# A change to a kernel

A Trainium2 kernel in Tile. Each change is traced through the code before it is run; then its result is given, and at the end why.

## The inputs

From the reference program:

~~~python
D_MODEL = 1024
BATCH = 1
SEQ = 256
DEPTH = 1
GRID_W = 64
CTX_LEN = 256
N_HEADS = 8
HEAD_DIM = 64
ATT_W = N_HEADS * HEAD_DIM
WIN_H = 8
WIN_W = 16
POOL_WINDOWS = (2, 4, 8, 16)
POOL_GROUPS = 4
POOL_DIM = 128
POOL_W = POOL_GROUPS * POOL_DIM
PROJ_W = 3 * ATT_W + POOL_W + 2 * D_MODEL
SPLIT_POINTS = (ATT_W, 2 * ATT_W, 3 * ATT_W, 3 * ATT_W + POOL_W, 3 * ATT_W + POOL_W + D_MODEL)
N_GROUPS = 4
EXPERTS_PER_GROUP = 8
N_EXPERTS = N_GROUPS * EXPERTS_PER_GROUP
TOP_K_EXPERT = 2
D_EXPERT = 512
N_MOD = 6
DEEPNORM_ALPHA = (2.0 * DEPTH) ** 0.25
DEEPNORM_BETA = (8.0 * DEPTH) ** -0.25
LN_EPS = 1e-5
NEG_INF = -1e30
kernel_name = "hybrid_natten_pool_hmoe_dit"
~~~

The reference program's inputs, by name, type and shape:

~~~text
x: float32 [1, 256, 1024]
c: float32 [1, 1024]
ctx: float32 [1, 256, 1024]
c_ctx: float32 [1024]
ln_in_g: float32 [1024]
ln_in_b: float32 [1024]
w_mod: float32 [1, 1024, 6144]
b_mod: float32 [1, 6144]
w_in: float32 [1, 1024, 4096]
rpb: float32 [1, 8, 15, 31]
w_pool_grp: float32 [1, 4, 128, 128]
pool_scale: float32 [1, 512]
w_attn_proj: float32 [1, 512, 1024]
w_pool_proj: float32 [1, 512, 1024]
w_out: float32 [1, 1024, 1024]
ln1_g: float32 [1, 1024]
ln1_b: float32 [1, 1024]
w_router_group: float32 [1, 1024, 4]
b_router_group: float32 [1, 4]
w_router_expert: float32 [1, 1024, 32]
b_router_expert: float32 [1, 32]
w_expert_gate: float32 [1, 32, 1024, 512]
w_expert_up: float32 [1, 32, 1024, 512]
w_expert_down: float32 [1, 32, 512, 1024]
ln2_g: float32 [1, 1024]
ln2_b: float32 [1, 1024]
~~~

## The kernel

This version passes the check below. Parts that the changes do not touch are left out, as marked.

~~~python
from contextlib import ExitStack
import concourse.bass as bass
import concourse.tile as tile
from concourse import mybir
from concourse.bass import ds
from concourse._compat import with_exitstack
F32 = mybir.dt.float32
F32R = mybir.dt.float32r
BF = mybir.dt.bfloat16
I32 = mybir.dt.int32
AF = mybir.ActivationFunctionType
OP = mybir.AluOpType
AX = mybir.AxisListType
PSUM = bass.MemoryType.PSUM
D = 1024
KD = 8
T = 256
H = 8
NE = 32
FE = 512
CAP = 64
OV = 25
EG = 2
ALPHA = 2.0 ** 0.25
EPS = 1e-5
NEG = -1e30
WINS = (2, 4, 8, 16)
PIECES = (slice(0, 512), slice(512, 768), slice(768, 1024))
@with_exitstack
def block_kernel(ctx, tc, x, cx, cols, rows, gate_bias, bands, w_mod, w_in, bias, w_grp, w_attn, w_pool, w_out,
                 w_rg, w_re, b_r, w_gate, w_up, w_down, out):
    nc = tc.nc
    P = 128
    keep = ctx.enter_context(tc.tile_pool(name="keep", bufs=1))
    longs = ExitStack()
    N = longs.enter_context(tc.tile_pool(name="N", bufs=1))
    ring = ctx.enter_context(tc.tile_pool(name="ring", bufs=8, side="right"))
    ps = ctx.enter_context(tc.tile_pool(name="ps", bufs=1, space=PSUM))
    V = nc.vector
    def acc(name):
        return ps.tile([P, 512], F32, tag="acc", bufs=4, name=name)
    def two(name):
        return ps.tile([P, 512], F32, tag="two", bufs=2, name=name)
    def tmpb(name):
        return ps.tile([P, 512], F32, tag="tmp", bufs=2, name=name)
    def big(shape, name):
        return ring.tile(shape, F32, tag="big", name=name)
    def split(hi, lo, src, low=None):
        nc.scalar.copy(hi, src)
        (low or V).tensor_sub(lo, src, hi.bitcast(F32))
    def mm3(o, ws, i0, ms, j0, start, stop):
        for n, (a, b) in enumerate(((0, 0), (0, 1), (1, 0))):
            nc.tensor.matmul(o, lhsT=ws[a][i0], rhs=ms[b][j0], start=start and n == 0, stop=stop and n == 2,
                             skip_group_check=True)
    def flat(t):
        return t.rearrange("p a b -> p (a b)")
    ALL = slice(None)
    colt = keep.tile([P, 84], F32, name="colt")
    nc.sync.dma_start(colt, cols)
    G_IN, B_IN, B_SH, B_SC, C_LAT, C_CTX, L1G, L1B, B_SH2, B_SC2, P_SC = range(0, 88, 8)
    ident = keep.tile([P, P], F32, name="ident")
    nc.gpsimd.memset(ident, 1.0)
    nc.gpsimd.affine_select(ident, ident, pattern=[[1, P]], compare_op=OP.is_equal, fill=0.0, base=0,
                            channel_multiplier=-1)
    epst = keep.tile([P, 1], F32, name="epst")
    nc.gpsimd.memset(epst, EPS)
    selc = N.tile([P, 2], F32, name="selc")
    nc.gpsimd.tensor_add(selc, ident[:, 0:2], ident[:, 32:34])
    nc.gpsimd.tensor_add(selc, selc, ident[:, 64:66])
    nc.gpsimd.tensor_add(selc, selc, ident[:, 96:98])
    ones = N.tile([P, P], F32, name="ones")
    nc.gpsimd.memset(ones, 1.0)
    onesb = N.tile([P, P], BF, name="onesb")
    nc.gpsimd.memset(onesb, 1.0)
    before = N.tile([P, P], BF, name="before")
    nc.gpsimd.affine_select(before, onesb, pattern=[[1, P]], compare_op=OP.is_gt, fill=0.0, base=0,
                            channel_multiplier=-1)
    iota = keep.tile([P, CAP], F32, name="iota")
    nc.gpsimd.iota(iota, pattern=[[1, CAP]], base=0, channel_multiplier=0, allow_small_or_imprecise_dtypes=True)
    zeros = N.tile([P, 256], F32, name="zeros")
    nc.gpsimd.memset(zeros, 0.0)
    rev = N.tile([P, NE], F32, name="rev")
    nc.gpsimd.iota(rev, pattern=[[-1, NE]], base=NE, channel_multiplier=0, allow_small_or_imprecise_dtypes=True)
    hrow = [N.tile([P, D], F32, name=f"hrow{i}") for i in range(2)]
    g2b = keep.tile([P, D], F32, name="g2b")
    sil = N.tile([P, KD, 32], F32, name="sil")
    kv = keep.tile([P, 8, 512], F32, tag="k16", name="kv")
    kT, vr = kv[:, 0:4, :], kv[:, 4:8, :]
    xbs = ExitStack()
    XB = xbs.enter_context(tc.tile_pool(name="XB", bufs=2))
    wss = ExitStack()
    W = wss.enter_context(tc.tile_pool(name="W", bufs=4))
    xas = ExitStack()
    XA = xas.enter_context(tc.tile_pool(name="XA", bufs=2))
    gts = ExitStack()
    G = gts.enter_context(tc.tile_pool(name="G", bufs=1))
    atts = ExitStack()
    Q = atts.enter_context(tc.tile_pool(name="Q", bufs=1))
    S1 = atts.enter_context(tc.tile_pool(name="S1", bufs=2))
    ctxs = ExitStack()
    C = ctxs.enter_context(tc.tile_pool(name="C", bufs=2))
    def x4(X, name, dt=F32):
        return X.tile([P, D], dt, tag="x4", bufs=2, name=name)
    def moments(src, name):
        st = keep.tile([P, 2, 6], F32, tag="st", bufs=2, name=name + "st")
        for i in range(2):
            V.bn_stats(st[:, i, :], src[i])
        mv = keep.tile([P, 4], F32, tag="mv", bufs=4, name=name + "mv")
        V.bn_aggr(mv[:, 0:2], flat(st))
        nc.scalar.activation(mv[:, 2:3], mv[:, 1:2], AF.Sqrt, bias=epst, scale=1.0)
        V.reciprocal(mv[:, 3:4], mv[:, 2:3])
        return mv
    def halves(t):
        return [t[:, 512 * j:512 * j + 512] for j in range(2)]
# ... lines 115 to 118 left out
    mu4 = N.tile([P, 4], F32, name="mu4")
# ... lines 120 to 124 left out
    def load_mod(k):
        wms[k] = big([P, KD, 2, P], f"wm{k}")
        for s in range(2):
            nc.sync.dma_start(wms[k][:, :, s, :], w_mod_k[:, :, D * s + P * k:D * s + P * k + P])
    def load_qk(k):
        if k % 2 == 0:
            wqs[k] = wqs[k + 1] = big([P, 2, D], f"wq{k}")
        nc.sync.dma_start(wqs[k][:, k % 2, :], w_in_k[:, k, 0:D])
# ... lines 133 to 139 left out
    def normalise(i):
        mv = moments(halves(xn[i]), f"x{i}")
        if i % 2:
            V.tensor_scalar(xn[i], xn[i], mv[:, 0:1], mv[:, 3:4], op0=OP.subtract, op1=OP.mult)
        else:
            V.scalar_tensor_tensor(mv[:, 2:3], mv[:, 0:1], -1.0, mv[:, 3:4], op0=OP.mult, op1=OP.mult)
            nc.scalar.activation(xn[i], xn[i], AF.Identity, bias=mv[:, 2:3], scale=mv[:, 3:4])
    def wsplit(src, name, low=None):
        hi = W.tile([P, 512], F32R, tag="whi", name=name + "h")
        lo = W.tile([P, 512], F32R, tag="wlo", name=name + "l")
        split(hi, lo, src, low)
        return hi, lo
    hL = G.tile([P, 2, KD, 256], F32R, name="hL")
    hC = C.tile([P, 2, KD, 256], F32R, bufs=1, name="hC")
# ... lines 154 to 156 left out
    bst = Q.tile([P, H, 6, 64], F32, name="bst")
    qT = Q.tile([P, 4, 256], F32, name="qT")
    def modulation(k):
# ... lines 160 to 168 left out
        pms = C.tile([P, 2, P], F32, tag="pms", name=f"pms{k}")
# ... lines 170 to 172 left out
        mc = C.tile([P, 2, 2], F32, tag="mc", name=f"mc{k}")
        V.tensor_scalar(mc[:, 0], pm[:, 256:258], colt[:, B_SH + k:B_SH + k + 1], None, op0=OP.add)
        V.tensor_scalar(mc[:, 1], pm[:, 258:260], colt[:, B_SC + k:B_SC + k + 1], 1.0, op0=OP.add, op1=OP.add)
        sc = C.tile([P, 2, 2], F32, tag="sc", name=f"sc{k}")
# ... lines 177 to 180 left out
    def modulate(k, sc, js):
        pt = tmpb(f"pt{k}{js[0]}")
        hm = C.tile([P, 512], F32, tag="hm", name=f"hm{k}{js[0]}")
        for i in range(2 * js[0], 2 * js[-1] + 2):
            nc.tensor.transpose(pt[:, P * i:P * i + P], xn[i][:, P * k:P * k + P], ident)
        for j in js:
            hs = slice(256 * j, 256 * j + 256)
            V.tensor_scalar(hm[:, hs], pt[:, hs], sc[:, 1, j:j + 1], sc[:, 0, j:j + 1], op0=OP.mult, op1=OP.add)
            split(hTs[j][0][:, k, :], hTs[j][1][:, k, :], hm[:, hs])
    def queries_keys(k):
        ws = wsplit(wqs[k][:, k % 2, 0:512], f"wqs{k}")
        for m in range(4):
            mm3(qa[m // 2][:, 256 * (m % 2):256 * (m % 2) + 256], ws, (ALL, slice(P * m, P * m + P)),
                hTs[0], (ALL, k), k == 0 and m % 2 == 0, k == 7)
        ws = wsplit(wqs[k][:, k % 2, 512:1024], f"wks{k}")
        for m in range(4):
            for j in range(2):
                mm3(ka[m][:, 256 * j:256 * j + 256], ws, (ALL, slice(P * m, P * m + P)), hTs[j], (ALL, k),
                    k == 0 and j == 0, k == 7)
# ... lines 200 to 218 left out
        nc.gpsimd.affine_select(v, v, pattern=[[0, 48], [1, 48]], compare_op=OP.is_ge, fill=NEG, base=8,
                                channel_multiplier=-1)
        v = b[:, :, :, 16:64].rearrange("p h j c -> p (h j) c")
        nc.gpsimd.affine_select(v, v, pattern=[[0, 48], [-1, 48]], compare_op=OP.is_ge, fill=NEG, base=7 - 16,
                                channel_multiplier=1)
    gin, bin_ = (N.tile([P, D], F32, tag=f"bc{i}", name=f"gb{i}") for i in range(2))
# ... lines 225 to 229 left out
    G2c = keep.tile([P, KD], F32, name="G2c")
    B2c = keep.tile([P, KD], F32, name="B2c")
    shc = N.tile([P, KD], F32, name="shc")
    scc = N.tile([P, KD], F32, name="scc")
    gbias = N.tile([P, 2, 256], F32, name="gbias")
# ... lines 235 to 237 left out
    def mod_sum(n, E=V):
        wm = big([P, KD, 256], f"wr{n}")
        nc.sync.dma_start(wm, w_mod_k[:, :, 2048 + 256 * n:2304 + 256 * n])
        ms = N.tile([P, 256], F32, tag="ms", bufs=2, name=f"ms{n}")
# ... lines 242 to 254 left out
    def mod_use():
# ... lines 256 to 267 left out
        c = slice(2 * (n % 4), 2 * (n % 4) + 2)
        def cc(base):
            return colt[:, base + 2 * (n % 4):base + 2 * (n % 4) + 2]
        if n // 4 == 1:
# ... lines 272 to 277 left out
    def scores(n):
# ... lines 279 to 282 left out
        sb = S1.tile([P, 512], F32, tag="sb", bufs=4, name=f"sb{n}")
        mx = S1.tile([P, 8], F32, tag="mx", bufs=6, name=f"mx{n}")
# ... lines 285 to 288 left out
        nc.scalar.activation(sb, sb, AF.Exp, bias=mx[:, 2:3], scale=1.0, accum_out=mx[:, 3:4])
# ... lines 290 to 292 left out
    def turn_p(n):
        sb = sbs.pop(n)
        pt = tmpb(f"ptt{n}")
        for j in range(4):
            nc.tensor.transpose(pt[:, P * j:P * j + P], sb[:, P * j:P * j + P], ident)
        t = S.tile([P, 4, P], F32, tag="pT", bufs=4, name=f"pT{n}")
        nc.scalar.copy(flat(t), pt)
        pTs[n] = t
# ... lines 301 to 303 left out
    g1b = N.tile([P, D], F32, tag="bc0", name="g1b")
# ... lines 305 to 320 left out
    S = scrs.enter_context(tc.tile_pool(name="S", bufs=2))
    yaT = [x4(XA, f"yaT{i}", F32R).rearrange("p (k t) -> p k t", k=4) for i in range(2)]
    pTs = {}
    for i in range(16):
# ... lines 325 to 330 left out
        tt, m = i // 8, i % 8 // 2
        ts = slice(P * tt, P * tt + P)
        if m == 0:
            mod_use()
        if m == 1:
            mod_sum(4 + tt, nc.gpsimd)
        po = tmpb(f"po{tt}{m}")
        for j in range(4):
            for r in range(2):
                nc.tensor.matmul(po[64 * r:64 * r + 64, 0:P],
                                 lhsT=vr[:, j, 128 * m + 64 * r:128 * m + 64 * r + 64], rhs=pTs[i - 1 + r][:, j, :],
                                 start=j == 0, stop=j == 3)
        split(yaT[0][:, m, ts], yaT[1][:, m, ts], po[:, 0:P])
    scrs.close()
    atts.close()
    B = gts.enter_context(tc.tile_pool(name="B", bufs=1))
    ring2 = ctx.enter_context(tc.tile_pool(name="ring2", bufs=4, side="right"))
    wpa = keep.tile([P, 4, D], F32, tag="k16", name="wpa")
    band = big([P, 4, 2, 256], "band")
    nc.sync.dma_start(band, bands)
    ur = B.tile([P, 2, 512], F32, name="ur")
    ua = [two(f"ua{i}") for i in range(2)]
    for k in range(KD):
        if k % 4 == 0:
            wu = big([P, 4, 512], f"wu{k}")
            nc.sync.dma_start(wu, w_in_k[:, k:k + 4, 1536:2048])
        mod_use()
        if k in (1, 4):
            mod_sum(6 + k // 4)
        ws = wsplit(wu[:, k % 4, :], f"wus{k}")
        for i in range(2):
            mm3(ua[i], hTs[0], (ALL, k, slice(P * i, P * i + P)), ws, (ALL, ALL), k == 0, k == 7)
    for i in range(2):
        nc.scalar.copy(ur[:, i, :], ua[i])
    wgt = B.tile([P, 4, P], F32, name="wgt")
    nc.sync.dma_start(wgt, w_grp.rearrange("g i o -> i g o"))
    ypT = [x4(XB, f"ypT{i}", F32R).rearrange("p (k t) -> p k t", k=4) for i in range(2)]
    for g in range(4):
        pp = tmpb(f"pp{g}")
        for i in range(2):
            nc.tensor.matmul(pp[:, 0:256], lhsT=ur[:, i, P * g:P * g + P], rhs=band[:, g, i, :], start=i == 0,
                             stop=i == 1)
        pd = B.tile([P, 256], F32, tag="pd", bufs=2, name=f"pd{g}")
        nc.scalar.copy(pd, pp[:, 0:256])
        pq = tmpb(f"pq{g}")
        nc.tensor.matmul(pq[:, 0:256], lhsT=wgt[:, g, :], rhs=pd, start=True, stop=True)
        py = B.tile([P, 256], F32, tag="pd", bufs=2, name=f"py{g}")
        nc.scalar.activation(py, pq[:, 0:256], AF.Copy, scale=colt[:, P_SC + g:P_SC + g + 1])
        split(ypT[0][:, g, :], ypT[1][:, g, :], py)
    sg = [ring2.tile([P, KD, 256], F32, tag="big2", name=f"sg{b}") for b in range(2)]
    for b in range(2):
        ga = [acc(f"ga{b}{i}") for i in range(4)]
        for k in range(KD):
            if k % 2 == 0:
                wg = big([P, 2, D], f"wg{b}{k}")
                nc.sync.dma_start(wg, w_in_k[:, k:k + 2, 2048 + D * b:2048 + D * b + D])
            for j in range(2):
                ws = wsplit(wg[:, k % 2, 512 * j:512 * j + 512], f"wgs{b}{k}{j}", nc.gpsimd if j > b else V)
                for m in range(4):
                    mm3(ga[2 * j + m // 2][:, 256 * (m % 2):256 * (m % 2) + 256], ws,
                        (ALL, slice(P * m, P * m + P)), hTs[0], (ALL, k), k == 0 and m % 2 == 0, k == 7)
            mod_use()
            if k in ((0, 2, 4, 6), (2, 5))[b]:
                mod_sum(8 + k // 2 if b == 0 else 12 + k // 4)
        for i in range(4):
            nc.scalar.activation(flat(sg[b][:, 2 * i:2 * i + 2, :]), ga[i], AF.Sigmoid)
    gts.close()
    ring3 = ctx.enter_context(tc.tile_pool(name="ring3", bufs=3, side="right"))
    for b, w in enumerate((w_attn, w_pool)):
        wk = w.rearrange("(k p) f -> p k f", p=P)
        pj = [acc(f"pj{b}{i}") for i in range(4)]
        for k in range(4):
            if k % 2 == 0:
                wp = big([P, 2, D], f"wp{b}{k}") if b else wpa[:, k:k + 2, :]
                nc.sync.dma_start(wp, wk[:, k:k + 2, :])
            for j in range(2):
                ws = wsplit(wp[:, k % 2, 512 * j:512 * j + 512], f"wps{b}{k}{j}")
                for m in range(4):
                    mm3(pj[2 * j + m // 2][:, 256 * (m % 2):256 * (m % 2) + 256], ws,
                        (ALL, slice(P * m, P * m + P)), (yaT, ypT)[b], (ALL, k),
                        k == 0 and m % 2 == 0, k == 3)
            mod_use()
            if k == 1:
                mod_sum(14 + b)
        if b == 0:
            xas.close()
            ring5 = ctx.enter_context(tc.tile_pool(name="ring5", bufs=1, side="right"))
        if b == 1:
            mT = keep.tile([P, 2, KD, 256], F32R, tag="k16", name="mT")
        for i in range(4):
            s = flat(sg[b][:, 2 * i:2 * i + 2, :])
            V.tensor_mul(s, pj[i], s)
            if b == 1:
                o = flat(sg[0][:, 2 * i:2 * i + 2, :])
                nc.gpsimd.tensor_add(o, o, s)
                split(flat(mT[:, 0, 2 * i:2 * i + 2, :]), flat(mT[:, 1, 2 * i:2 * i + 2, :]), o)
    rw = N.tile([P, D], F32, tag="bc1", name="rw")
    wr, GW, BW = (rw[:, 288 * i:288 * i + 288].rearrange("p (k e) -> p k e", k=KD) for i in range(3))
    wr4 = wr.rearrange("p (a b) e -> p a b e", a=4)
    for w, e in ((w_rg, slice(0, 4)), (w_re, slice(4, 36))):
        for a in range(4):
            nc.sync.dma_start(wr4[:, a, :, e], w.rearrange("(a p b) e -> a p b e", a=4, b=2)[a])
    V.tensor_mul(GW, wr, G2c.unsqueeze(2).to_broadcast([P, KD, 36]))
    V.tensor_mul(BW, wr, B2c.unsqueeze(2).to_broadcast([P, KD, 36]))
    gb = N.tile([P, 72], F32, name="gb")
    for i, t in enumerate((GW, BW)):
        V.tensor_reduce(gb[:, 36 * i:36 * i + 36], t.rearrange("p k e -> p e k"), axis=AX.X, op=OP.add)
    brow = N.tile([1, 36], F32, name="brow")
    nc.sync.dma_start(brow, b_r)
    V.tensor_add(gb[0:1, 36:72], gb[0:1, 36:72], brow)
    pgb = tmpb("pgb")[:, 0:72]
    nc.tensor.matmul(pgb, lhsT=ones, rhs=gb, start=True, stop=True)
    gbs = N.tile([P, 72], F32, name="gbs")
    V.tensor_copy(gbs, pgb)
    w_out_k = w_out.rearrange("(k p) f -> p k f", p=P)
    pl = two("pl")
    rT = [x4(XB, f"rT{j}").rearrange("p (k t) -> p k t", k=4) for j in range(2)]
    lgT = N.tile([36, 256], F32, name="lgT")
    mT2 = (mT[:, 0], mT[:, 1])
    rst = [N.tile([P, 2, 6], F32, name=f"rst{i}") for i in range(2)]
    def logits(j, ts, k0):
        for k in range(4):
            nc.tensor.matmul(pl[0:36, ts], lhsT=GW[:, 4 * j + k, :], rhs=rT[j][:, k, ts], start=j == 0 and k == 0,
                             stop=j == 1 and k == 3, skip_group_check=True)
    for j in range(2):
        cs = slice(512 * j, 512 * j + 512)
        oa = [acc(f"oa{i}{j}") for i in range(2)]
        todo = []
        for k in range(KD):
            if k % 4 == 0:
                wo = big([P, 4, 512], f"wo{j}{k}")
                nc.sync.dma_start(wo, w_out_k[:, k:k + 4, cs])
            nc.gpsimd.tensor_mul(wo[:, k % 4, :], wo[:, k % 4, :], g1b[:, cs])
            ws = wsplit(wo[:, k % 4, :], f"wos{j}{k}")
            if k < 4:
                for i in range(2):
                    mm3(oa[i], mT2, (ALL, k, slice(P * i, P * i + P)), ws, (ALL, ALL), k == 0, False)
            else:
                todo.append((k, ws))
        for i in range(2):
            ts = slice(P * i, P * i + P)
            for k, ws in todo:
                mm3(oa[i], mT2, (ALL, k, ts), ws, (ALL, ALL), False, k == 7)
            h = hrow[i][:, cs]
            V.scalar_tensor_tensor(h, h, ALPHA, oa[i], op0=OP.mult, op1=OP.add)
            V.bn_stats(rst[i][:, j, :], h)
            pt = tmpb(f"pth{i}{j}")
            hv = h.rearrange("p (a q b) -> p a b q", a=2, b=2)
            for k in range(4):
                nc.tensor.transpose(pt[:, P * k:P * k + P], hv[:, k // 2, k % 2, :], ident)
            nc.scalar.copy(rT[j][:, :, ts], pt.rearrange("p (a b) -> p a b", a=4))
        if j == 0:
            logits(0, slice(0, 256), 0)
    wss.close()
    ring4 = ctx.enter_context(tc.tile_pool(name="ring4", bufs=2, side="right"))
    mvs = []
    for i in range(2):
        logits(1, slice(P * i, P * i + P), 4)
    xbs.close()
    ring6 = ctx.enter_context(tc.tile_pool(name="ring6", bufs=1, side="right"))
    lg = N.tile([P, 2, 36], F32, name="lg")
    hx = keep.tile([P, 2, 2, KD, P], F32R, tag="k16", name="hx")
    for i in range(2):
        mv = N.tile([P, 5], F32, name=f"rmv{i}")
        V.bn_aggr(mv[:, 0:2], flat(rst[i]))
        nc.scalar.activation(mv[:, 2:3], mv[:, 1:2], AF.Sqrt, bias=epst, scale=1.0)
        V.reciprocal(mv[:, 3:4], mv[:, 2:3])
        V.tensor_scalar(mv[:, 4:5], mv[:, 3:4], -1.0, None, op0=OP.mult)
        mvs.append(mv)
    for i in range(2):
        ts = slice(P * i, P * i + P)
        nc.scalar.copy(lgT[:, ts], pl[0:36, ts])
        pq = tmpb(f"pq_{i}")[:, 0:36]
        nc.tensor.transpose(pq, lgT[:, ts], ident[0:36, 0:36])
        V.scalar_tensor_tensor(lg[:, i, :], gbs[:, 0:36], mvs[i][:, 0:1], pq, op0=OP.mult, op1=OP.subtract)
        V.scalar_tensor_tensor(lg[:, i, :], lg[:, i, :], mvs[i][:, 4:5], gbs[:, 36:72], op0=OP.mult, op1=OP.add)
    for i in range(2):
        V.tensor_scalar(hrow[i], hrow[i], mvs[i][:, 0:1], mvs[i][:, 3:4], op0=OP.subtract, op1=OP.mult)
        zv = hrow[i].rearrange("p (a q b) -> p a b q", a=4, b=2)
        hv = [hx[:, a, i].rearrange("p (a b) q -> p a b q", a=4) for a in range(2)]
        nc.scalar.copy(hv[0], zv)
        nc.gpsimd.tensor_sub(hv[1], zv, hv[0].bitcast(F32))
    def rt(shape, name):
        return N.tile(shape, F32, name=name)
    def bc(a, n):
        return a.unsqueeze(2).to_broadcast([P, 2, n])
    def ttr(o, a, b, op, m):
        V.tensor_tensor_reduce(o, a, b, 1.0, -3.0e38, op, OP.max, m)
    gm = rt([P, 2], "gm")
    V.tensor_reduce(gm, lg[:, :, 0:4], axis=AX.X, op=OP.max)
    g4 = rt([P, 2, 4], "g4")
    gx = rt([P, 2], "gx")
    V.tensor_tensor(g4, lg[:, :, 0:4], bc(gm, 4), op=OP.is_equal)
    for i in range(2):
        ttr(g4[:, i], g4[:, i], rev[:, NE - 4:NE], OP.mult, gx[:, i:i + 1])
    for i in range(2):
        V.tensor_scalar(g4[:, i], g4[:, i], gx[:, i:i + 1], -3.0e38, op0=OP.not_equal, op1=OP.mult)
    se = [rt([P, 2, NE], f"se{j}") for j in range(2)]
    mm = rt([P, 2, 2], "mm")
    for i in range(2):
        ttr(se[0][:, i].rearrange("p (g e) -> p g e", g=4), lg[:, i, 4:36].rearrange("p (g e) -> p g e", g=4),
            g4[:, i, :].unsqueeze(2).to_broadcast([P, 4, 8]), OP.add, mm[:, i, 0:1])
    eq = [rt([P, 2, NE], f"eq{j}") for j in range(2)]
    oh = [rt([P, 2, NE], f"oh{j}") for j in range(2)]
    ox = rt([P, 2, 2], "ox")
    asg = N.tile([P, 2, NE], BF, name="asg")
    for j in range(2):
        V.tensor_tensor(eq[j], se[j], bc(mm[:, :, j], NE), op=OP.is_equal)
        for i in range(2):
            ttr(eq[j][:, i], eq[j][:, i], rev, OP.mult, ox[:, i, j:j + 1])
        for i in range(2):
            if j == 0:
                V.tensor_scalar(oh[0][:, i], eq[0][:, i], ox[:, i, 0:1], -3.0e38, op0=OP.is_equal, op1=OP.mult)
            else:
                V.scalar_tensor_tensor(asg[:, i], eq[1][:, i], ox[:, i, 1:2], oh[0][:, i], op0=OP.is_equal,
                                       op1=OP.add)
        if j == 0:
            for i in range(2):
                ttr(se[1][:, i], se[0][:, i], oh[0][:, i], OP.add, mm[:, i, 1:2])
            for i in range(2):
                V.tensor_scalar(oh[0][:, i], eq[0][:, i], ox[:, i, 0:1], None, op0=OP.is_equal)
    for i in range(2):
        V.tensor_scalar(oh[1][:, i], eq[1][:, i], ox[:, i, 1:2], None, op0=OP.is_equal)
    E = nc.gpsimd
    ge = rt([P, 2, 4], "ge")
    E.tensor_sub(ge, lg[:, :, 0:4], bc(gm, 4))
    nc.scalar.activation(ge, ge, AF.Exp)
    gs = rt([P, 2, 2], "gs")
    E.tensor_add(gs, ge[:, :, 0:2], ge[:, :, 2:4])
    E.tensor_add(gs[:, :, 0], gs[:, :, 0], gs[:, :, 1])
    ee = rt([P, 2], "ee")
    E.tensor_sub(ee, mm[:, :, 1], mm[:, :, 0])
    nc.scalar.activation(ee, ee, AF.Exp)
    dn = rt([P, 2], "dn")
    E.tensor_mul(dn, ee, gs[:, :, 0])
    E.tensor_add(dn, dn, gs[:, :, 0])
    pw = rt([P, 2, 2], "pw")
    V.reciprocal(pw[:, :, 0], dn)
    E.tensor_mul(pw[:, :, 1], pw[:, :, 0], ee)
    comb = keep.tile([P, 2, NE], F32, name="comb")
    E.tensor_mul(comb, oh[0], bc(pw[:, :, 0], NE))
    E.tensor_mul(oh[1], oh[1], bc(pw[:, :, 1], NE))
    E.tensor_add(comb, comb, oh[1])
    pos = keep.tile([P, 2, NE], F32, name="pos")
    for i in range(2):
        pl = tmpb(f"pc_{i}")
        if i == 1:
            nc.tensor.matmul(pl[:, 0:NE], lhsT=onesb, rhs=asg[:, 0, :], start=True, stop=False)
        nc.tensor.matmul(pl[:, 0:NE], lhsT=before, rhs=asg[:, i, :], start=i == 0, stop=True)
        V.scalar_tensor_tensor(pos[:, i, :], pl[:, 0:NE], 1.0, asg[:, i, :], op0=OP.add, op1=OP.mult)
        V.tensor_scalar(pos[:, i, :], pos[:, i, :], -1.0, None, op0=OP.add)
    pl = tmpb("pcnt")
    for i in range(2):
        nc.tensor.matmul(pl[:, 0:NE], lhsT=onesb, rhs=asg[:, i, :], start=i == 0, stop=i == 1)
    cnt = keep.tile([P, 1], I32, name="cnt")
    V.tensor_reduce(cnt, pl[:, 0:NE], axis=AX.X, op=OP.max)
    longs.close()
    M = ctx.enter_context(tc.tile_pool(name="M", bufs=2))
    ring7 = ctx.enter_context(tc.tile_pool(name="ring7", bufs=1, side="right"))
    def dispatch(n, posv, combv, io, tag):
        w = n * CAP
        OH = M.tile([P, 2, w], F32R, tag="OH", bufs=1, name="OH" + tag)
        OG = M.tile([P, 2, w], F32, tag="OG", name="OG" + tag)
        for i in range(2):
            o = OH[:, i, :].rearrange("p (e s) -> p e s", e=n)
            V.tensor_tensor(o, io.unsqueeze(1).to_broadcast([P, n, CAP]),
                            posv[:, i, :].unsqueeze(2).to_broadcast([P, n, CAP]), op=OP.is_equal)
        for i in range(2):
            o = OH[:, i, :].rearrange("p (e s) -> p e s", e=n)
            V.tensor_tensor(OG[:, i, :].rearrange("p (e s) -> p e s", e=n), o.bitcast(F32),
                            combv[:, i, :].unsqueeze(2).to_broadcast([P, n, CAP]), op=OP.mult)
        xg = M.tile([P, KD, w], F32, tag="xg", name="xg" + tag)
        def step(k2):
            pd = tmpb("pd" + tag + str(k2))
            for kk in range(2):
                k = 2 * k2 + kk
                for a in range(4):
                    nc.tensor.matmul(pd[:, w * kk:w * kk + w], lhsT=hx[:, a % 2, a // 2, k, :],
                                     rhs=OH[:, a // 2, :], start=a == 0, stop=a == 3)
                src = pd[:, w * kk:w * kk + w]
                if kk:
                    nc.scalar.activation(xg[:, k, :], src, AF.Identity, bias=B2c[:, k:k + 1], scale=G2c[:, k:k + 1])
                else:
                    V.tensor_scalar(xg[:, k, :], src, G2c[:, k:k + 1], B2c[:, k:k + 1], op0=OP.mult, op1=OP.add)
        return xg, OG, step
    def gate_up(xg, c0, wgu, tag, mid=None):
# ... lines 617 to 624 left out
        si = M.tile([P, 256], F32, tag="si", bufs=1, name="si" + tag)
# ... lines 626 to 628 left out
    def turn(si, tag):
        pt = tmpb("pat" + tag)
        for m in range(2):
            nc.tensor.transpose(pt[:, P * m:P * m + P], si[:, P * m:P * m + P], ident)
        aT = M.tile([P, 2, 2, CAP], F32, tag="aT", bufs=2, name="aT" + tag)
        nc.scalar.copy(aT.rearrange("p a b c -> p (a b c)"), pt[:, 0:256])
        return aT
    def down(aT, wd, ypt, par, tag):
        y = tmpb("y" + tag)
        for f in range(4):
            w = wd(f)
            for d in range(2):
                nc.tensor.matmul(y[64 * d:64 * d + 64], lhsT=aT[:, f % 2, f // 2, :],
                                 rhs=w[:, 512 * d:512 * d + 512], start=f == 0, stop=f == 3)
        yp = ypt()
        for d in range(2):
            V.tensor_mul(yp[64 * par:64 * par + 64, 512 * d:512 * d + 512], y[64 * d:64 * d + 64],
                         g2b[64 * d:64 * d + 64, 512 * d:512 * d + 512])
        return yp
    def spread_back(OG, c0, n, tag):
        po = tmpb("pot" + tag)
        for i in range(2):
            nc.tensor.transpose(po[0:n, P * i:P * i + P], OG[:, i, c0:c0 + n], ident)
        OT = M.tile([P, 256], F32, tag="OT", bufs=1, name="OT" + tag)
        V.tensor_copy(OT[0:n], po[0:n, 0:256])
        return OT
    r1, r2, r3, r4 = (ring, "big"), (ring2, "big2"), (ring3, "big3"), (ring4, "big4")
    order = [r2] * 2 + [r3] * 3 + [r1] * 4 + [r2] * 2 + [r1] * 4 + [r4] * 2 + [(ring6, "big6"), (ring7, "big7")]
    order.insert(5, (ring5, "big5"))
    slot = [0]
    def wtile(shape, name):
        r, t = order[slot[0] % 20]
        slot[0] += 1
        return r.tile(shape, F32, tag=t, name=name)
    def load_gate_up(e):
        ts = []
        for q in range(4):
            t = wtile([P, 2, 2, 512], f"wgu{e}_{q}")
            for s, w in enumerate((w_gate, w_up)):
                nc.sync.dma_start(t[:, s], w[e].rearrange("(a p b) f -> a p b f", a=4, b=2)[q])
            ts.append(t)
        return lambda k: ts[k // 2][:, :, k % 2, :]
    def load_down(e):
        ts = []
        for q in range(2):
            t = wtile([P, 2, D], f"wd{e}_{q}")
            wk = w_down[e].rearrange("(k p) f -> p k f", p=P)
            for c in PIECES if e == NE - 1 and q == 1 else (ALL,):
                nc.sync.dma_start(t[:, :, c], wk[:, 2 * q:2 * q + 2, c])
            ts.append(t)
        return lambda f: ts[f // 2][:, f % 2, :]
    ya = [[acc(f"ya{i}{d}") for d in range(2)] for i in range(2)]
    def group(e0, n):
        es = slice(e0, e0 + n)
        return dispatch(n, pos[:, :, es], comb[:, :, es], iota, f"d{e0}")
    def overflow():
        with tc.For_i(0, NE, 1) as ev:
            pe = M.tile([P, 2, 2], F32, tag="pe", bufs=1, name="pe")
            V.tensor_copy(pe[:, 0, :].unsqueeze(2), pos[:, :, ds(ev, 1)])
            V.tensor_copy(pe[:, 1, :].unsqueeze(2), comb[:, :, ds(ev, 1)])
            def wgu(k):
                t = M.tile([P, 2, 512], F32, tag="yp", bufs=1, name=f"owg{k}")
                for s, w in enumerate((w_gate, w_up)):
                    nc.sync.dma_start(t[:, s:s + 1, :],
                                      w[ds(ev, 1)].rearrange("o (a p b) f -> p (o a) b f", a=4, b=2)[:, k // 2, k % 2:k % 2 + 1, :])
                return t
            def wd(f):
                t = M.tile([P, 1, D], F32, tag="yp", bufs=1, name=f"owd{f}")
                nc.sync.dma_start(t, w_down[ds(ev, 1)].rearrange("o (k p) f -> p (o k) f", p=P)[:, f:f + 1, :])
                return t[:, 0, :]
            for b in range(1, T // CAP):
                io = M.tile([P, CAP], F32, tag="io", bufs=1, name=f"io{b}")
                V.tensor_scalar(io, iota, float(CAP * b), None, op0=OP.add)
                xg, OG, step = dispatch(1, pe[:, 0, :].unsqueeze(2), pe[:, 1, :].unsqueeze(2), io, f"o{b}")
                si = gate_up(xg, 0, wgu, f"o{b}", lambda k: k % 2 or step(k // 2))
                yp = down(turn(si, f"o{b}"), wd, lambda: M.tile([P, D], F32, tag="yp", bufs=1, name=f"ypo{b}"), 0, f"o{b}")
                OT = spread_back(OG, 0, CAP, f"o{b}")
                for i in range(2):
                    for d in range(2):
                        cs = slice(512 * d, 512 * d + 512)
                        po = tmpb(f"po{b}{i}{d}")
                        nc.tensor.matmul(po, lhsT=OT[0:CAP, P * i:P * i + P], rhs=yp[0:CAP, cs], start=True,
                                         stop=True)
                        V.tensor_add(res[:, i, cs], res[:, i, cs], po)
    def two_rows(i, name):
        r, t = wtile([P, 2, D], name + "r"), wtile([P, 2, D], name)
        nc.sync.dma_start(r[0:1], rows[:, D * i:D * i + 2 * D])
        for j in range(2):
            for d in range(2):
                c = slice(512 * d, 512 * d + 512)
                nc.gpsimd.partition_broadcast(t[:, j, c], r[0:1, j, c])
        return t
    def first_residual():
        r = wtile([P, 2, D], "res")
        l1 = two_rows(2, "l1")
        for i in range(2):
            o = r[:, i]
            a, b = (hx[:, j, i].rearrange("p (a b) q -> p a b q", a=4).bitcast(F32) for j in range(2))
            V.tensor_add(o.rearrange("p (a q b) -> p a b q", a=4, b=2), a, b)
            V.scalar_tensor_tensor(o, o, ALPHA, l1[:, 0], op0=OP.mult, op1=OP.mult)
            V.scalar_tensor_tensor(o, l1[:, 1], ALPHA, o, op0=OP.mult, op1=OP.add)
        return r
    loaded, groups, acts, outs = {}, {}, {}, {}
    def load_ahead(e):
        if e < NE - 2:
            loaded[e] = (load_gate_up(e), load_down(e))
        elif e == NE - 2:
            gus = [load_gate_up(i) for i in (e, e + 1)]
            for i in range(2):
                loaded[e + i] = (gus[i], load_down(e + i))
    def finish(e):
        if e % 2 == 0:
            OG = groups[e // 2][1]
            outs[e // 2] = (spread_back(OG, 0, 2 * CAP, f"e{e}"), M.tile([P, D], F32, tag="yp", bufs=1, name=f"yp{e}"))
        OT, yp = outs[e // 2]
        down(acts.pop(e), loaded.pop(e)[1], lambda: yp, e % 2, f"e{e}")
        if e % 2 == 1:
            for i in range(2):
                for d in range(2):
                    nc.tensor.matmul(ya[i][d], lhsT=OT[:, P * i:P * i + P], rhs=yp[:, 512 * d:512 * d + 512],
                                     start=e == 1, stop=e == NE - 1)
    load_ahead(0)
    load_ahead(1)
    groups[0] = group(0, EG)
    acts_in = {}
    def ahead(g):
        if g not in groups:
            groups[g] = group(EG * g, EG)
            for k2 in range(4):
                groups[g][2](k2)
    for e in range(NE):
        if e == OV - 1:
            res = first_residual()
        load_ahead(e + 2)
        if e == NE - 4:
            l2 = two_rows(4, "l2")
        def mid(k):
            if e == 0 and k % 2 == 0:
                groups[0][2](k // 2)
            if e - 1 in acts_in and k == 1:
                acts[e - 1] = turn(acts_in.pop(e - 1), f"e{e - 1}")
            if e - 1 in acts and k == 2 and e != NE - 1:
                finish(e - 1)
        if e % 2 == 0 and e:
            ahead(e // 2)
        acts_in[e] = gate_up(groups[e // 2][0], CAP * (e % 2), loaded[e][0], f"e{e}", mid)
        if e in (0, OV):
            acts[e] = turn(acts_in.pop(e), f"e{e}")
            finish(e)
        if e % 2 == 1 and e != OV and e + 1 < NE:
            ahead(e // 2 + 1)
        if e == OV:
            most = nc.values_load(cnt[0:1, 0:1], min_val=0, max_val=T)
            with tc.If(most > CAP):
                overflow()
        if e == OV + 1:
            for i in range(2):
                for d in range(2):
# ... lines 787 to 790 left out
    wd = loaded.pop(NE - 1)[1]
    OT, yp = outs[NE // 2 - 1]
    ys = [t(f"yl{n}") for n, t in enumerate((two, two, tmpb))]
    def piece(n, fs):
        c, y = PIECES[n], ys[n]
        w = (c.stop - c.start) // 2
        for f in fs:
            for d in range(2):
                nc.tensor.matmul(y[64 * d:64 * d + 64, 0:w], lhsT=aT[:, f % 2, f // 2, :],
                                 rhs=wd(f)[:, c.start + w * d:c.start + w * d + w], start=f == 0, stop=f == 3)
        if fs[-1] == 3:
            for d in range(2):
                o = slice(c.start + w * d, c.start + w * d + w)
                V.tensor_mul(yp[64:128, o], y[64 * d:64 * d + 64, 0:w], g2b[64 * d:64 * d + 64, o])
    def gather(n):
        c = PIECES[n]
        for i in range(2):
            nc.tensor.matmul(ya[i][c.start // 512][:, c.start % 512:c.start % 512 + c.stop - c.start],
                             lhsT=OT[:, P * i:P * i + P], rhs=yp[:, c], start=False, stop=n != 1)
# ... lines 810 to 815 left out
    fin = keep.tile([P, 2, D], F32, tag="k16", name="fin")
    mvs = []
    for i in range(2):
        st = M.tile([P, 4, 6], F32, name=f"fst{i}", bufs=1)
        for j in range(4):
            V.bn_stats(st[:, j, :], ya[i][j // 2][:, 256 * (j % 2):256 * (j % 2) + 256])
        mv = M.tile([P, 5], F32, name=f"fmv{i}", bufs=1)
# ... lines 823 to 840 left out
def kernel(**inputs):
# ... lines 842 to 845 left out
    def col(v):
        return np.asarray(v).reshape(-1, 128).T
    def pair(v):
        return np.asarray(v).reshape(4, 128, 2).transpose(1, 0, 2).reshape(128, 8)
# ... lines 850 to 872 left out
    bias = rpb[:, row_off[:, :, None, None], col_off[None, None]]
# ... lines 874 to 881 left out
    for n, v in arrays.items():
        v = np.ascontiguousarray(v)
        feed[f"in_{n}_dram"] = v
        args.append(nc.dram_tensor(f"in_{n}_dram", v.shape, mybir.dt.from_np(v.dtype), kind="ExternalInput").ap())
    args.append(nc.dram_tensor("out_0_dram", (T, D), F32, kind="ExternalOutput").ap())
# ... lines 887 to 891 left out
~~~

## The check

Each version is built for the chip and then run in the instruction-level simulator with its race detector on. The run must end, and the outputs must be finite and agree with the reference within bounds. A version can fail by a data race, a semaphore race, a deadlock, NaN or inf, wrong values, a read of memory that it has not written, or a refusal by the build. The simulator fills memory that was never written with NaN and refuses most reads of bytes that still belong to an earlier tile. Tile gives a tile its slot at its first write; tiles of one tag take their slots in the order in which the code first writes them, while other ready work may be reordered; a deadlock over slots is found when the kernel is built. The race detector takes semaphore waits and drains, with what follows from them, as order. Queue order serves between TensorE's matmuls and transposes, except in the row-tile case below; on another engine it does not order a compute instruction's write after an earlier compute instruction's read, whatever the distance. It also counts as data races, when nothing orders them, two engines on one PSUM bank and 32-partition quadrant, reads included; two matmuls from different row tiles of one tiling mode into one bank and quadrant; and two Pool instructions in which different Q7 cores both read or both write the same 16 partitions, the cores being counted from each operand's start partition. A wait on an engine's compute instruction covers its earlier compute instructions. Most reads of SBUF or PSUM bytes last written under another tensor's name are refused, padding included.

## Change 1, to the kernel above

~~~diff
--- before.py
+++ after.py
@@ -1,4 +1,5 @@
 from contextlib import ExitStack
+from heapq import heappop, heappush
 import concourse.bass as bass
 import concourse.tile as tile
 from concourse import mybir
@@ -34,7 +35,7 @@
     keep = ctx.enter_context(tc.tile_pool(name="keep", bufs=1))
     longs = ExitStack()
     N = longs.enter_context(tc.tile_pool(name="N", bufs=1))
-    ring = ctx.enter_context(tc.tile_pool(name="ring", bufs=8, side="right"))
+    ring = ctx.enter_context(tc.tile_pool(name="ring", bufs=1, side="right"))
     ps = ctx.enter_context(tc.tile_pool(name="ps", bufs=1, space=PSUM))
     V = nc.vector
     def acc(name):
@@ -43,8 +44,10 @@
         return ps.tile([P, 512], F32, tag="two", bufs=2, name=name)
     def tmpb(name):
         return ps.tile([P, 512], F32, tag="tmp", bufs=2, name=name)
+    turns = [0]
     def big(shape, name):
-        return ring.tile(shape, F32, tag="big", name=name)
+        turns[0] += 1
+        return ring.tile(shape, F32, tag=f"big{(turns[0] - 1) % 8}", name=name)
     def split(hi, lo, src, low=None):
         nc.scalar.copy(hi, src)
         (low or V).tensor_sub(lo, src, hi.bitcast(F32))
@@ -76,7 +79,7 @@
     nc.gpsimd.affine_select(before, onesb, pattern=[[1, P]], compare_op=OP.is_gt, fill=0.0, base=0,
                             channel_multiplier=-1)
     iota = keep.tile([P, CAP], F32, name="iota")
-    nc.gpsimd.iota(iota, pattern=[[1, CAP]], base=0, channel_multiplier=0, allow_small_or_imprecise_dtypes=True)
+    nc.gpsimd.iota(iota, pattern=[[1, CAP]], base=1, channel_multiplier=0, allow_small_or_imprecise_dtypes=True)
     zeros = N.tile([P, 256], F32, name="zeros")
     nc.gpsimd.memset(zeros, 0.0)
     rev = N.tile([P, NE], F32, name="rev")
@@ -344,7 +347,7 @@
     scrs.close()
     atts.close()
     B = gts.enter_context(tc.tile_pool(name="B", bufs=1))
-    ring2 = ctx.enter_context(tc.tile_pool(name="ring2", bufs=4, side="right"))
+    ring2 = ctx.enter_context(tc.tile_pool(name="ring2", bufs=1, side="right"))
     wpa = keep.tile([P, 4, D], F32, tag="k16", name="wpa")
     band = big([P, 4, 2, 256], "band")
     nc.sync.dma_start(band, bands)
@@ -377,7 +380,7 @@
         py = B.tile([P, 256], F32, tag="pd", bufs=2, name=f"py{g}")
         nc.scalar.activation(py, pq[:, 0:256], AF.Copy, scale=colt[:, P_SC + g:P_SC + g + 1])
         split(ypT[0][:, g, :], ypT[1][:, g, :], py)
-    sg = [ring2.tile([P, KD, 256], F32, tag="big2", name=f"sg{b}") for b in range(2)]
+    sg = [ring2.tile([P, KD, 256], F32, tag=f"b{b}", name=f"sg{b}") for b in range(2)]
     for b in range(2):
         ga = [acc(f"ga{b}{i}") for i in range(4)]
         for k in range(KD):
@@ -395,7 +398,7 @@
         for i in range(4):
             nc.scalar.activation(flat(sg[b][:, 2 * i:2 * i + 2, :]), ga[i], AF.Sigmoid)
     gts.close()
-    ring3 = ctx.enter_context(tc.tile_pool(name="ring3", bufs=3, side="right"))
+    ring3 = ctx.enter_context(tc.tile_pool(name="ring3", bufs=1, side="right"))
     for b, w in enumerate((w_attn, w_pool)):
         wk = w.rearrange("(k p) f -> p k f", p=P)
         pj = [acc(f"pj{b}{i}") for i in range(4)]
@@ -443,15 +446,14 @@
     gbs = N.tile([P, 72], F32, name="gbs")
     V.tensor_copy(gbs, pgb)
     w_out_k = w_out.rearrange("(k p) f -> p k f", p=P)
-    pl = two("pl")
+    pls = [two(f"pl{i}") for i in range(2)]
     rT = [x4(XB, f"rT{j}").rearrange("p (k t) -> p k t", k=4) for j in range(2)]
-    lgT = N.tile([36, 256], F32, name="lgT")
     mT2 = (mT[:, 0], mT[:, 1])
     rst = [N.tile([P, 2, 6], F32, name=f"rst{i}") for i in range(2)]
-    def logits(j, ts, k0):
+    def logits(j, i):
         for k in range(4):
-            nc.tensor.matmul(pl[0:36, ts], lhsT=GW[:, 4 * j + k, :], rhs=rT[j][:, k, ts], start=j == 0 and k == 0,
-                             stop=j == 1 and k == 3, skip_group_check=True)
+            nc.tensor.matmul(pls[i][:, 0:36], lhsT=rT[j][:, k, P * i:P * i + P], rhs=GW[:, 4 * j + k, :],
+                             start=j == 0 and k == 0, stop=j == 1 and k == 3)
     for j in range(2):
         cs = slice(512 * j, 512 * j + 512)
         oa = [acc(f"oa{i}{j}") for i in range(2)]
@@ -480,12 +482,13 @@
                 nc.tensor.transpose(pt[:, P * k:P * k + P], hv[:, k // 2, k % 2, :], ident)
             nc.scalar.copy(rT[j][:, :, ts], pt.rearrange("p (a b) -> p a b", a=4))
         if j == 0:
-            logits(0, slice(0, 256), 0)
+            for i in range(2):
+                logits(0, i)
     wss.close()
-    ring4 = ctx.enter_context(tc.tile_pool(name="ring4", bufs=2, side="right"))
+    ring4 = ctx.enter_context(tc.tile_pool(name="ring4", bufs=1, side="right"))
     mvs = []
     for i in range(2):
-        logits(1, slice(P * i, P * i + P), 4)
+        logits(1, i)
     xbs.close()
     ring6 = ctx.enter_context(tc.tile_pool(name="ring6", bufs=1, side="right"))
     lg = N.tile([P, 2, 36], F32, name="lg")
@@ -498,24 +501,26 @@
         V.tensor_scalar(mv[:, 4:5], mv[:, 3:4], -1.0, None, op0=OP.mult)
         mvs.append(mv)
     for i in range(2):
-        ts = slice(P * i, P * i + P)
-        nc.scalar.copy(lgT[:, ts], pl[0:36, ts])
-        pq = tmpb(f"pq_{i}")[:, 0:36]
-        nc.tensor.transpose(pq, lgT[:, ts], ident[0:36, 0:36])
-        V.scalar_tensor_tensor(lg[:, i, :], gbs[:, 0:36], mvs[i][:, 0:1], pq, op0=OP.mult, op1=OP.subtract)
+        V.scalar_tensor_tensor(lg[:, i, :], gbs[:, 0:36], mvs[i][:, 0:1], pls[i][:, 0:36], op0=OP.mult, op1=OP.subtract)
         V.scalar_tensor_tensor(lg[:, i, :], lg[:, i, :], mvs[i][:, 4:5], gbs[:, 36:72], op0=OP.mult, op1=OP.add)
     for i in range(2):
-        V.tensor_scalar(hrow[i], hrow[i], mvs[i][:, 0:1], mvs[i][:, 3:4], op0=OP.subtract, op1=OP.mult)
-        zv = hrow[i].rearrange("p (a q b) -> p a b q", a=4, b=2)
         hv = [hx[:, a, i].rearrange("p (a b) q -> p a b q", a=4) for a in range(2)]
-        nc.scalar.copy(hv[0], zv)
-        nc.gpsimd.tensor_sub(hv[1], zv, hv[0].bitcast(F32))
+        z = N.tile([P, D], F32, tag=f"bc{i}", name=f"z{i}")
+        V.tensor_tensor(mvs[i][:, 2:3], mvs[i][:, 0:1], mvs[i][:, 4:5], op=OP.mult)
+        for o, v in ((hv[0], hrow[i].rearrange("p (a q b) -> p a b q", a=4, b=2)), (z, hrow[i])):
+            nc.scalar.activation(o, v, AF.Identity, bias=mvs[i][:, 2:3], scale=mvs[i][:, 3:4])
+        nc.gpsimd.tensor_sub(hv[1], z.rearrange("p (a q b) -> p a b q", a=4, b=2), hv[0].bitcast(F32))
     def rt(shape, name):
         return N.tile(shape, F32, name=name)
+    def kt(shape, name):
+        return keep.tile(shape, F32, name=name)
     def bc(a, n):
         return a.unsqueeze(2).to_broadcast([P, 2, n])
     def ttr(o, a, b, op, m):
         V.tensor_tensor_reduce(o, a, b, 1.0, -3.0e38, op, OP.max, m)
+    warm = two("warm")
+    for _ in range(4):
+        nc.tensor.matmul(warm[0:36], lhsT=lg[:, 1, :], rhs=hrow[1][:, 0:512], start=True, stop=True)
     gm = rt([P, 2], "gm")
     V.tensor_reduce(gm, lg[:, :, 0:4], axis=AX.X, op=OP.max)
     g4 = rt([P, 2, 4], "g4")
@@ -531,7 +536,7 @@
         ttr(se[0][:, i].rearrange("p (g e) -> p g e", g=4), lg[:, i, 4:36].rearrange("p (g e) -> p g e", g=4),
             g4[:, i, :].unsqueeze(2).to_broadcast([P, 4, 8]), OP.add, mm[:, i, 0:1])
     eq = [rt([P, 2, NE], f"eq{j}") for j in range(2)]
-    oh = [rt([P, 2, NE], f"oh{j}") for j in range(2)]
+    oh = [kt([P, 2, NE], f"oh{j}") for j in range(2)]
     ox = rt([P, 2, 2], "ox")
     asg = N.tile([P, 2, NE], BF, name="asg")
     for j in range(2):
@@ -552,19 +557,19 @@
     for i in range(2):
         V.tensor_scalar(oh[1][:, i], eq[1][:, i], ox[:, i, 1:2], None, op0=OP.is_equal)
     E = nc.gpsimd
-    ge = rt([P, 2, 4], "ge")
+    ge = kt([P, 2, 4], "ge")
     E.tensor_sub(ge, lg[:, :, 0:4], bc(gm, 4))
     nc.scalar.activation(ge, ge, AF.Exp)
-    gs = rt([P, 2, 2], "gs")
+    gs = kt([P, 2, 2], "gs")
     E.tensor_add(gs, ge[:, :, 0:2], ge[:, :, 2:4])
     E.tensor_add(gs[:, :, 0], gs[:, :, 0], gs[:, :, 1])
-    ee = rt([P, 2], "ee")
+    ee = kt([P, 2], "ee")
     E.tensor_sub(ee, mm[:, :, 1], mm[:, :, 0])
     nc.scalar.activation(ee, ee, AF.Exp)
-    dn = rt([P, 2], "dn")
+    dn = kt([P, 2], "dn")
     E.tensor_mul(dn, ee, gs[:, :, 0])
     E.tensor_add(dn, dn, gs[:, :, 0])
-    pw = rt([P, 2, 2], "pw")
+    pw = kt([P, 2, 2], "pw")
     V.reciprocal(pw[:, :, 0], dn)
     E.tensor_mul(pw[:, :, 1], pw[:, :, 0], ee)
     comb = keep.tile([P, 2, NE], F32, name="comb")
@@ -578,7 +583,6 @@
             nc.tensor.matmul(pl[:, 0:NE], lhsT=onesb, rhs=asg[:, 0, :], start=True, stop=False)
         nc.tensor.matmul(pl[:, 0:NE], lhsT=before, rhs=asg[:, i, :], start=i == 0, stop=True)
         V.scalar_tensor_tensor(pos[:, i, :], pl[:, 0:NE], 1.0, asg[:, i, :], op0=OP.add, op1=OP.mult)
-        V.tensor_scalar(pos[:, i, :], pos[:, i, :], -1.0, None, op0=OP.add)
     pl = tmpb("pcnt")
     for i in range(2):
         nc.tensor.matmul(pl[:, 0:NE], lhsT=onesb, rhs=asg[:, i, :], start=i == 0, stop=i == 1)
@@ -589,7 +593,7 @@
     ring7 = ctx.enter_context(tc.tile_pool(name="ring7", bufs=1, side="right"))
     def dispatch(n, posv, combv, io, tag):
         w = n * CAP
-        OH = M.tile([P, 2, w], F32R, tag="OH", bufs=1, name="OH" + tag)
+        OH = keep.tile([P, 2, EG * CAP], F32R, tag="OH", name="OH" + tag)[:, :, 0:w]
         OG = M.tile([P, 2, w], F32, tag="OG", name="OG" + tag)
         for i in range(2):
             o = OH[:, i, :].rearrange("p (e s) -> p e s", e=n)
@@ -652,18 +656,19 @@
         OT = M.tile([P, 256], F32, tag="OT", bufs=1, name="OT" + tag)
         V.tensor_copy(OT[0:n], po[0:n, 0:256])
         return OT
-    r1, r2, r3, r4 = (ring, "big"), (ring2, "big2"), (ring3, "big3"), (ring4, "big4")
-    order = [r2] * 2 + [r3] * 3 + [r1] * 4 + [r2] * 2 + [r1] * 4 + [r4] * 2 + [(ring6, "big6"), (ring7, "big7")]
-    order.insert(5, (ring5, "big5"))
-    slot = [0]
-    def wtile(shape, name):
-        r, t = order[slot[0] % 20]
-        slot[0] += 1
-        return r.tile(shape, F32, tag=t, name=name)
+    r1 = [(ring, f"big{(turns[0] + i) % 8}") for i in range(8)]
+    r2, r3, r4 = ([(p, f"b{i}") for i in range(n)] for p, n in ((ring2, 4), (ring3, 3), (ring4, 2)))
+    order = r2[2:4] + r3 + [(ring5, "b0")] + r1[0:4] + r2[0:2] + r1[4:8] + r4 + [(ring6, "b0"), (ring7, "b0")]
+    free = [(i - 100.0, i) for i in range(20)]
+    def wtile(shape, name, until):
+        t, n = heappop(free)
+        heappush(free, (until, n))
+        r, tag = order[n]
+        return r.tile(shape, F32, tag=tag, name=name)
     def load_gate_up(e):
         ts = []
         for q in range(4):
-            t = wtile([P, 2, 2, 512], f"wgu{e}_{q}")
+            t = wtile([P, 2, 2, 512], f"wgu{e}_{q}", 15 * e + (2, 4, 11, 14)[q])
             for s, w in enumerate((w_gate, w_up)):
                 nc.sync.dma_start(t[:, s], w[e].rearrange("(a p b) f -> a p b f", a=4, b=2)[q])
             ts.append(t)
@@ -671,7 +676,7 @@
     def load_down(e):
         ts = []
         for q in range(2):
-            t = wtile([P, 2, D], f"wd{e}_{q}")
+            t = wtile([P, 2, D], f"wd{e}_{q}", 15 * e + 21 + q)
             wk = w_down[e].rearrange("(k p) f -> p k f", p=P)
             for c in PIECES if e == NE - 1 and q == 1 else (ALL,):
                 nc.sync.dma_start(t[:, :, c], wk[:, 2 * q:2 * q + 2, c])
@@ -710,8 +715,8 @@
                         nc.tensor.matmul(po, lhsT=OT[0:CAP, P * i:P * i + P], rhs=yp[0:CAP, cs], start=True,
                                          stop=True)
                         V.tensor_add(res[:, i, cs], res[:, i, cs], po)
-    def two_rows(i, name):
-        r, t = wtile([P, 2, D], name + "r"), wtile([P, 2, D], name)
+    def two_rows(i, name, at, until):
+        r, t = wtile([P, 2, D], name + "r", at), wtile([P, 2, D], name, until)
         nc.sync.dma_start(r[0:1], rows[:, D * i:D * i + 2 * D])
         for j in range(2):
             for d in range(2):
@@ -719,8 +724,8 @@
                 nc.gpsimd.partition_broadcast(t[:, j, c], r[0:1, j, c])
         return t
     def first_residual():
-        r = wtile([P, 2, D], "res")
-        l1 = two_rows(2, "l1")
+        r = wtile([P, 2, D], "res", 15 * OV + 17)
+        l1 = two_rows(2, "l1", 15 * OV - 22, 15 * OV - 21)
         for i in range(2):
             o = r[:, i]
             a, b = (hx[:, j, i].rearrange("p (a b) q -> p a b q", a=4).bitcast(F32) for j in range(2))
@@ -761,7 +766,7 @@
             res = first_residual()
         load_ahead(e + 2)
         if e == NE - 4:
-            l2 = two_rows(4, "l2")
+            l2 = two_rows(4, "l2", 15 * e - 8, 1000)
         def mid(k):
             if e == 0 and k % 2 == 0:
                 groups[0][2](k // 2)
~~~

### Trace

**Step 1. The diff, hunk by hunk.**
- Import: `heappop`, `heappush`.
- `ring` goes to `bufs=1`, and `big` cycles through tags `big0`..`big7`.
- `iota` base goes from 0 to 1. Later, `pos` loses its `-1.0` pass.
- `ring2`, `ring3`, `ring4` go to `bufs=1`. `sg` takes tags `b0`, `b1`.
- Logits: two banks `pls[i]` of tag "two", with operands swapped. `lgT` and its copy and transpose go.
- Normalisation: `hrow` is no longer rewritten. New `z{i}` on tags `bc0`/`bc1`; `mvs[i][:, 2:3]` is rewritten.
- `warm`: a third tile of tag "two", with four unread matmuls.
- `oh`, `ge`, `gs`, `ee`, `dn`, `pw` move from `N` to `keep`. `OH` moves from `M` to `keep`.
- `wtile` picks the slot by a heap of `until` values; `load_gate_up`, `load_down`, `two_rows` and `first_residual` pass those values.

**Step 2. 1-based positions.** `pos = (pl + 1) * asg` is now 1, 2, ... for an assigned token and 0 otherwise. `iota` is 1..64, so 0 matches nothing and rank r matches slot r-1. In overflow, `io = iota + 64*b` covers 65..128 for b=1, as needed. `cnt` comes from the counts in `pcnt`, not from `pos`. Consistent.

**Step 3. Logits.** `lhsT=rT[j][:, k, P*i:P*i+P]` is [128, 128 tokens] and `rhs=GW[:, 4*j+k, :]` is [128, 36]; the product is [tokens, 36], which is what `lg` wants. Each `pls[i]` is a whole 2 KiB bank, so the two open groups do not clear each other's bits; the Trainium skill's PSUM page puts the cleared zone at one bank by the written quadrants. `V.scalar_tensor_tensor` has one PSUM input, `pls[i]`. Legal, same sign as before.

**Step 4. `z` and `warm`.** Does `z0` overwrite `g1b`? The last `g1b` read is the `tensor_mul` at j=1, k=7, earlier; `rw` in `bc1` is last read through `GW` in `logits(1, 1)`. Both slots free. The bias is mean * (-rstd), the scale rstd, so `hv[0]` and `z` are the normalised row, and `hv[1] = z - hv[0]`. `mv[:, 2:3]` was last needed by `reciprocal`. `warm` takes the bank of `pl0` once `lg[:, 0]` has been formed; its inputs `lg` and `hrow[1]` are written, and nobody reads it. Nothing wrong here.

**Step 5. Space.** `keep` gains 512 B (`oh`), about 160 B and 1024 B (`OH`). `N` loses the same `oh` and small tiles plus `lgT`'s 1024 B. In the `M` phase, `M` loses 1024 B. Net growth is under 1 KiB. Every printed ring tile is 8192 B per partition, so eight tags equal eight bufs.

**Step 6. Heap, first trips.** `free` starts at -100..-81 for slots 0..19. `load_ahead(0)` takes slots 0-5, `load_ahead(1)` 6-11. Trip 0 loads expert 2 into 12-17. Trip 1 loads expert 3 into 18, 19 and then the slots with until 2, 4, 11, 14, all expert 0's gate/up, used by `gate_up` in trip 0. The `sg` slots (`ring2` `b0`, `b1`) are reused after the projections.

**Step 7. Heap, a middle trip e.** The minimum is popped each time, so the heap keeps the 20 largest values. Before `load_ahead(e + 2)` they are all of e and e+1, then 15e + {7, 6, -1, -4, -8, -9, -11, -13}. Six pops take -13, -11, -9, -8, -4, -1: gate/up of e-1 and down of e-2, all finished in the code before trip e. No slot is awaited from the future.

**Step 8. Trip 24, `first_residual`.** Base 360. `res` pops 347 and pushes 392. `l1r` pops 349 and pushes 353. `l1` then pops the minimum, which is 351, a different slot from 353. So r and t differ. `load_ahead(26)` pops 352, 353, 354, 356, 359, 362; the last waits for `gate_up(24)`, which does not need expert 26. No cycle.

**Step 9. Trips 25 to 27.** Trip 25 pops 364, 366, 367, 371, 374, 377. Trip 26 pops 379, 381, 382, 386, 389 and one of the two 392s (`res` or `wgu26_0`), awaited from within trip 26. The printed lines give those readers no need of expert 28 (lines 787 to 790 are left out). Trip 27 pops the other 392, 394, 396, 397, 401, 404.

**Step 10. Trip 28 (`e == NE - 4`).** `load_ahead(30)` stands before `l2`, and 30 == NE-2, so it loads experts 30 and 31: 12 pops. The heap before it: 407, 409, 411, 412, 416, 419, 422, 424, 426, 427, 431, 434, 437, 439, 441, 442, 446, 449, 456, 457. The 12 pops take 407 through 434. The pushes are 452, 454, 461, 464, 467, 469, 476, 479, 471, 472, 486, 487. The minimum is now 437.

Next, `l2 = two_rows(4, "l2", 15 * e - 8, 1000)` has `at` = 412. In `r, t = wtile([P, 2, D], name + "r", at), wtile([P, 2, D], name, until)`, the first call pops 437 with its slot n and pushes (412, n). The second pops the minimum. Is anything below 412? The rest start at 439. So it pops (412, n): `l2r` and `l2` get the same pool and tag, at `bufs=1`.

**Step 11. What that slot does.** The first write of `l2` is `nc.gpsimd.partition_broadcast(t[:, j, c], r[0:1, j, c])`, which needs the slot, so `l2r` must be released. `l2r` is released after its last reader, and its four readers are those same broadcasts. The first broadcast waits for itself and the three after it. Could another buffer serve? The tag has one. Could the schedule escape by reordering? The cycle is inside one instruction's needs. In the earlier version, two successive turns in `order` gave r and t different slots.

**Step 12. Remaining places.** `OH` in `keep` is one slot as before, sliced to w; the overflow's w=64 slice is written before it is read. `gate_up`, `mod_use`, `mod_sum` and `scores` are partly left out; nothing here rests on them.

**Step 13. Weighing.** Numerics, banks and space hold in the printed lines. The one fault is certain on every schedule: `l2` needs the slot that its own source `l2r` holds. Expected: the build reports a slot deadlock before any simulation.

Verdict before the run: it deadlocks (chance of passing: 4 in 100).

### Result

The version deadlocked.

~~~text
DeadlockException: Deadlock detected!
Tile l2_5847 (needed by I-5849, InstPartitionBroadcast from kernel.py::724) is waiting for a slot of tag 'big3' of pool 'ring' (bufs=1); all of that tag's slots are held by l2r_5846.
If the tiles on a line above must be live at the same time, raise bufs= for their tag or give some of them another tag.
  line 892, in kernel: with tile.TileContext(nc) as tc:
~~~

## Trying a fix

Steps 10 and 11 found this: `l2_5847`, first written by I-5849 at line 724, wants tag 'big3' of pool 'ring' (bufs=1), held by `l2r_5846`. Key 412 undercuts 439. The repair needs a key above 439 for `l2r`; `l1` already gets a separate slot, 351 against 353.

~~~diff
--- before.py
+++ after.py
@@ -767,5 +767,5 @@
         load_ahead(e + 2)
         if e == NE - 4:
-            l2 = two_rows(4, "l2", 15 * e - 8, 1000)
+            l2 = two_rows(4, "l2", 15 * e + 20, 1000)
         def mid(k):
             if e == 0 and k % 2 == 0:
~~~

At trip 28 `l2r` pops 437 and pushes 440, so `l2` pops 439, another slot. Both belonged to expert 29's gate and up weights, so the load and broadcasts wait for `gate_up(29)`, which has no need of `l2`. No printed `wtile` call follows, and space is unchanged. The remaining risk is a simulation fault that the build's deadlock hid, or an unexpected use in left-out lines; neither seems likely. Chance of passing: 87 in 100.

The patched version passed the check.

The pass confirms that a higher key for `l2r` cures the fault; this version was not run on a chip. The cause's "The repair needs a key above 439" is too strong: with the call moved before `load_ahead(e + 2)`, key 412 also gives two different slots, since the pops are then 407 and 409; that placement was not run. The patch keeps the whole change, but `l2r` and `l2` must wait for `gate_up(29)` to read the buffers; at the earlier place they would take buffers of expert 27's gate and up weights instead. The hunks on `iota`, `pls`, `z`, `warm` and `OH` passed together, none tested alone.

## Why change 1 failed

The heap's rule decides: a key pushed by one `wtile` call is popped by the next if it is below every other key, whatever its tile still has to do. A predicted time is no proof of release. With one slot per tag, two tiles that must be live together then share a slot. Before the change, the turns of `order` never gave one slot to two successive calls. The heap is in the code, and the one slot per tag is in the message.

On a chip. The build stops while the instructions are being ordered, so no program exists and nothing reaches a chip.

The trace in hindsight. Step 10 decided it, and step 11 drew the cycle. The recount agrees: the 20 keys before trip 28, the 12 pops, minimum 437, `at` 412, four broadcasts. Step 9's remark on expert 28 rested on left-out lines, as it says. The deadlock did not test the steps on numerics and banks; the patched version keeps the new `iota`, `pls`, `z`, `warm` and `OH` code and passed the check, which bears them out.

To carry over. When slots are picked from a heap by predicted release time, check every call that takes two live tiles in a row: a first key below the minimum that is left after the first pop hands the same single-buffer tag to the second tile.
